# Layer with two gated FFNs, S5 branch, multi-head attention and embedding gate

A Trainium2 kernel in Tile, and a series of changes to it. Each change is traced through the code, then its result is given.

The kernel runs one layer over 1024 tokens: a gated FFN, an S5 state-space branch beside multi-head attention, a gated merge, a second FFN and a gated embedding step, with layer norms between. Most matmul operands are split into a high and a low float32r part, and `mm3` accumulates three products per pair in PSUM; the pools `pup` and `pdn` hold these results. SBUF pools open and close by phase (`f1`, `s5` with `s5p`, `s5z`, `ckp`, `mla`, `f2`) beside `cst`, `wts`, `xts` and `sml`, which stay open throughout. `s5_branch` is a generator that the caller advances with `next(step)` so that its scans interleave with projections, and DRAM tiles such as `zd` and `latd` carry values between phases. Semaphores come from tracked reads and writes of each tile, and a new tile of a tag whose slots are all taken waits until an earlier tile has given up its slot.

## The inputs

The reference program's inputs, by name, type and shape:

~~~text
x: float32 [1, 1024, 1024]
p: float32 [1, 1, 1024, 256]
ffn1_w1: float32 [1, 1024, 2816]
ffn1_w3: float32 [1, 1024, 2816]
ffn1_w2: float32 [1, 2816, 1024]
ln1_g: float32 [1, 1024]
ln1_b: float32 [1, 1024]
w_in: float32 [1, 1024, 3232]
q_norm_g: float32 [1, 384]
kv_norm_g: float32 [1, 256]
w_uq: float32 [1, 384, 8, 96]
w_uk: float32 [1, 256, 8, 64]
w_uv: float32 [1, 256, 8, 64]
w_o_attn: float32 [1, 512, 1024]
ssm_lam_re_f: float32 [1, 32, 64]
ssm_lam_im_f: float32 [1, 32, 64]
ssm_log_dt_f: float32 [1, 32]
ssm_b_re_f: float32 [1, 32, 64, 16]
ssm_b_im_f: float32 [1, 32, 64, 16]
ssm_c_re_f: float32 [1, 32, 16, 64]
ssm_c_im_f: float32 [1, 32, 16, 64]
ssm_lam_re_b: float32 [1, 32, 64]
ssm_lam_im_b: float32 [1, 32, 64]
ssm_log_dt_b: float32 [1, 32]
ssm_b_re_b: float32 [1, 32, 64, 16]
ssm_b_im_b: float32 [1, 32, 64, 16]
ssm_c_re_b: float32 [1, 32, 16, 64]
ssm_c_im_b: float32 [1, 32, 16, 64]
ssm_d: float32 [1, 32, 16]
w_glu: float32 [1, 512, 512]
w_o_ssm: float32 [1, 512, 1024]
w_out: float32 [1, 1024, 1024]
ln2_g: float32 [1, 1024]
ln2_b: float32 [1, 1024]
ffn2_w1: float32 [1, 1024, 2816]
ffn2_w3: float32 [1, 1024, 2816]
ffn2_w2: float32 [1, 2816, 1024]
ln3_g: float32 [1, 1024]
ln3_b: float32 [1, 1024]
ple_w_proj: float32 [1, 256, 1024]
ple_w_gate: float32 [1, 1024, 1024]
ln4_g: float32 [1, 1024]
ln4_b: float32 [1, 1024]
~~~

## The kernel

This version passes the check below.

~~~python
from contextlib import ExitStack
from itertools import chain
import concourse.bass as bass
from concourse import mybir
from concourse.masks import make_identity
from concourse._compat import with_exitstack
F32 = mybir.dt.float32
F32R = mybir.dt.float32r
BF16 = mybir.dt.bfloat16
I32 = mybir.dt.int32
AF = mybir.ActivationFunctionType
ALU = mybir.AluOpType
AX = mybir.AxisListType
PSUM = bass.MemoryType.PSUM
DRAM = bass.MemoryType.DRAM
ALPHA = 2.0 ** 0.25
LN_EPS = 1e-5
RMS_EPS = 1e-6
D = 1024
NF = 22
HEADS = 8
SCALE = 96.0 ** -0.5
CH = 3
HB = 4
RAW = 4
@with_exitstack
def layer_kernel(ctx, tc, A, dbg=None):
    nc = tc.nc
    dbg = dbg or {}
    enter = ctx.enter_context
    V, S, G, PE = nc.vector, nc.scalar, nc.gpsimd, nc.tensor
    cst = enter(tc.tile_pool(name="cst", bufs=1))
    wts = enter(tc.tile_pool(name="wts", bufs=3))
    xts = enter(tc.tile_pool(name="xts", bufs=4))
    sml = enter(tc.tile_pool(name="sml", bufs=4))
    dram = enter(tc.tile_pool(name="dram", bufs=1, space=DRAM))
    pup = enter(tc.tile_pool(name="pup", bufs=2, space=PSUM))
    pdn = enter(tc.tile_pool(name="pdn", bufs=4, space=PSUM))
    idt = cst.tile([128, 128], F32, name="idt")
    make_identity(nc, idt)
    def split(src, hi, lo):
        S.activation(hi, src, AF.Copy)
        V.tensor_tensor(out=lo, in0=src, in1=hi.bitcast(F32), op=ALU.subtract)
    def load_raw(src, n=1024):
        raw = wts.tile([128, n], F32, tag="raw", bufs=RAW, name="raw")
        nc.sync.dma_start(raw, src)
        return raw
    def wload(src, tag="u", pool=None, bufs=None, n=1024):
        pool = pool or wts
        raw = load_raw(src, n)
        hi = pool.tile([128, n], F32R, tag=tag + "h", bufs=bufs, name="whi")
        lo = pool.tile([128, n], F32R, tag=tag + "l", bufs=bufs, name="wlo")
        split(raw, hi, lo)
        return hi, lo
    def mm3(out, pairs):
        n, last = 0, 3 * len(pairs) - 1
        for (ah, al), (bh, bl) in pairs:
            for a, b in ((ah, bh), (ah, bl), (al, bh)):
                PE.matmul(out, lhsT=a, rhs=b, start=(n == 0), stop=(n == last))
                n += 1
    def xtiles():
        hi = [xts.tile([128, 8, 512], F32R, tag="x", name="xhi") for _ in range(2)]
        lo = [xts.tile([128, 8, 512], F32R, tag="x", name="xlo") for _ in range(2)]
        return hi, lo
    def up(ps, w, xT, h):
        wh, wl = w
        mm3(ps, [((wh[:, k * 128:k * 128 + 128], wl[:, k * 128:k * 128 + 128]),
                  (xT[0][h][:, k, :], xT[1][h][:, k, :])) for k in range(8)])
    def up_pair(ps, ws, xT, h):
        for k in range(8):
            ks = slice(k * 128, k * 128 + 128)
            for p, (wh, wl) in zip(ps, ws):
                for i, (a, b) in enumerate(((wh, xT[0]), (wh, xT[1]), (wl, xT[0]))):
                    PE.matmul(p, lhsT=a[:, ks], rhs=b[h][:, k, :],
                              start=(k == 0 and i == 0), stop=(k == 7 and i == 2))
    def ln_params(g, b):
        gt = cst.tile([128, D], F32, tag="lng", name="lng")
        bt = cst.tile([128, D], F32, tag="lnb", name="lnb")
        nc.sync.dma_start(gt, g.to_broadcast([128, D]))
        nc.sync.dma_start(bt, b.to_broadcast([128, D]))
        return gt, bt
    def layer_norm(a, sums, gt, bt, pool, fast=False):
        nm, sq, v, y, rs = [sml.tile([128, 1], F32, tag=f"ln{i}", name=f"ln{i}") for i in range(5)]
        V.tensor_scalar(out=nm, in0=sums[:, 0:1], scalar1=sums[:, 1:2], scalar2=-1.0 / D,
                        op0=ALU.add, op1=ALU.mult)
        scratch = pool.tile([128, 1024], BF16, tag="s", bufs=2, name="scr")
        S.activation(scratch, a, AF.Square, bias=nm, accum_out=sq)
        V.tensor_scalar(out=v, in0=sq, scalar1=1.0 / D, scalar2=LN_EPS, op0=ALU.mult, op1=ALU.add)
        S.activation(sq, v, AF.Sqrt)
        V.reciprocal(y, sq)
        V.tensor_tensor(out=sq, in0=y, in1=y, op=ALU.mult)
        V.tensor_tensor(out=sq, in0=sq, in1=v, op=ALU.mult)
        V.tensor_scalar(out=sq, in0=sq, scalar1=-0.5, scalar2=1.5, op0=ALU.mult, op1=ALU.add)
        V.tensor_tensor(out=rs, in0=y, in1=sq, op=ALU.mult)
        if fast:
            V.scalar_tensor_tensor(out=a, in0=a, scalar=nm, in1=gt, op0=ALU.add, op1=ALU.mult)
            V.scalar_tensor_tensor(out=a, in0=a, scalar=rs, in1=bt, op0=ALU.mult, op1=ALU.add)
            return
        V.tensor_tensor(out=nm, in0=nm, in1=rs, op=ALU.mult)
        S.activation(a, a, AF.Identity, bias=nm, scale=rs)
        G.tensor_tensor(out=a, in0=a, in1=gt, op=ALU.mult)
        V.tensor_tensor(out=a, in0=a, in1=bt, op=ALU.add)
    def transpose_in(a, j, xT, late):
        hi, lo = xT
        h, c = divmod(j, 4)
        cs = slice(c * 128, c * 128 + 128)
        n = 4 if late else 8
        for k0 in range(0, 8, n):
            t = (pdn if late else pup).tile([128, n * 128], F32, tag="dn" if late else "up", name="tln")
            for k in range(n):
                PE.transpose(t[:, k * 128:k * 128 + 128], a[:, (k0 + k) * 128:(k0 + k) * 128 + 128], idt)
            split(t.rearrange("p (k n) -> p k n", k=n), hi[h][:, k0:k0 + n, cs], lo[h][:, k0:k0 + n, cs])
    def norm_in(steps, acc, gt, bt, xT, pool, done=None, lag=2):
        ready = []
        def bring(late):
            j = ready.pop(0)
            transpose_in(acc[j], j, xT, late)
            if done:
                done(j)
        def finish():
            while ready:
                bring(True)
        for j, sums in steps:
            layer_norm(acc[j], sums, gt, bt, pool, j > 5)
            ready.append(j)
            if len(ready) > lag:
                bring(False)
        return finish
    def down(acc, hs, ws, first, last):
        for j in range(8):
            sums = sml.tile([128, 2], F32, tag="sums", name="sums")
            for n in range(2):
                js, ns = slice(j * 128, j * 128 + 128), slice(n * 512, n * 512 + 512)
                p = pdn.tile([128, 512], F32, tag="dn", name="pd")
                mm3(p, [((h[0][:, js], h[1][:, js]), (w[0][:, ns], w[1][:, ns]))
                        for h, w in zip(hs, ws)])
                a = acc[j][:, ns]
                if first or last:
                    V.scalar_tensor_tensor(out=a, in0=a, scalar=ALPHA if first else 1.0, in1=p,
                                           op0=ALU.mult, op1=ALU.add,
                                           accum_out=sums[:, n:n + 1] if last else None)
                else:
                    V.tensor_tensor(out=a, in0=a, in1=p, op=ALU.add)
            yield j, sums
    def ffn(fp, acc, xT, w1, w3, w2, lead=None, between=None, after_first=None):
        cuts = [0, 1] + list(range(1 + CH, NF + 1, CH))
        for c0, c1 in zip(cuts, cuts[1:]):
            hs, ws = [], []
            for m in range(c0, c1):
                a, b = wload(w1[m]), wload(w3[m])
                if m == 0 and lead:
                    lead()
                ws.append(wload(w2[m], "d", fp, CH))
                pa = pup.tile([128, 1024], F32, tag="up", name="pa")
                pb = pup.tile([128, 1024], F32, tag="up", name="pb")
                hh = fp.tile([128, 1024], F32R, tag="hh", bufs=HB, name="hh")
                hl = fp.tile([128, 1024], F32R, tag="hl", bufs=HB, name="hl")
                hs.append((hh, hl))
                for h in range(2):
                    sl = slice(h * 512, h * 512 + 512)
                    if m == 0 and lead:
                        up_pair((pa[:, sl], pb[:, sl]), (a, b), xT, h)
                    else:
                        up(pa[:, sl], a, xT, h)
                        up(pb[:, sl], b, xT, h)
                    if m == 0 and h == 0 and between:
                        between()
                    s = fp.tile([128, 512], F32, tag="s", bufs=2, name="s")
                    S.activation(s, pa[:, sl], AF.Silu)
                    V.scalar_tensor_tensor(out=s, in0=s, scalar=0.5, in1=pb[:, sl],
                                           op0=ALU.mult, op1=ALU.mult)
                    split(s, hh[:, sl], hl[:, sl])
            if c0 == 0 and after_first:
                after_first()
            for step in down(acc, hs, ws, c0 == 0, c1 == NF):
                if c1 == NF:
                    yield step
    def tok(t):
        return t.rearrange("(p j) d -> j p d", j=8)
    gad = dram.tile([8, 128, 1024], F32, name="gad")
    gbd = dram.tile([8, 128, 1024], F32, name="gbd")
    mbd = dram.tile([8, 128, 1024], F32, name="mbd")
    latd = dram.tile([6, 128, 1024], F32, name="latd")
    rmsd = dram.tile([2, 128, 1024], F32, name="rmsd")
    ud = dram.tile([4, 128, 1024], F32, name="ud")
    zd = dram.tile([4, 128, 1024], F32, name="zd")
    def half(state, h):
        for w, p in zip(*state):
            up(p[:, h * 512:h * 512 + 512], w, x1T, h)
    def begin(jobs):
        state = ([wload(A[src][m]) for src, m, _, _ in jobs],
                 [pup.tile([128, 1024], F32, tag="up", name="pg") for _ in jobs])
        half(state, 0)
        return state
    def project(ev, jobs, state=None):
        state = state or begin(jobs)
        half(state, 1)
        for (_, m, func, dst), p in zip(jobs, state[1]):
            o = ev.tile([128, 1024], F32, tag="ev", bufs=2, name="og")
            S.activation(o, p, func)
            nc.sync.dma_start(dst[m], o)
        return o
    gates = ([("w_gb", m, AF.Sigmoid, gbd) for m in range(8)]
             + [("w_ga", m, AF.Sigmoid, gad) for m in range(8)])
    x1d = dram.tile([8, 128, 1024], F32, name="x1d")
    with tc.tile_pool(name="f1", bufs=1, reuse_waits="tile") as fp:
        acc = [fp.tile([128, 1024], F32, tag="acc", bufs=8, name="acc") for _ in range(8)]
        xT = xtiles()
        def load_x():
            for h in range(2):
                for k in range(8):
                    raw = wts.tile([128, 512], F32, tag="raw", bufs=RAW, name="rawx")
                    nc.sync.dma_start(raw, A["xT"][h, :, k, :])
                    split(raw, xT[0][h][:, k, :], xT[1][h][:, k, :])
        ln = []
        def load_acc():
            for j in range(8):
                nc.sync.dma_start(acc[j], tok(A["x"])[j])
            ln.extend(ln_params(A["ln1_g"], A["ln1_b"]))
        def spill(j):
            nc.sync.dma_start(x1d[j], acc[j])
            if "x1" in dbg:
                nc.sync.dma_start(tok(dbg["x1"])[j], acc[j])
        steps = ffn(fp, acc, xT, A["ffn1_w1"], A["ffn1_w3"], A["ffn1_w2"], load_x, None, load_acc)
        first = next(steps)
        x1T = xtiles()
        finish = norm_in(chain([first], steps), acc, *ln, x1T, fp, spill)
        us = [("w_u", m, AF.Copy, ud) for m in range(4)]
        state = begin(us[:2])
        finish()
    def latents(ev, tp):
        ones = tp.tile([128, 128], F32, name="ones")
        G.memset(ones, 1.0)
        for i, (m0, n) in enumerate(((0, 3), (3, 2))):
            ps = [pdn.tile([128, 512], F32, tag="dn", name="pms") for _ in range(2)]
            for m in range(m0, m0 + n):
                o = project(ev, [("w_lat", m, AF.Copy, latd)])
                for h in range(2):
                    sq = tp.tile([128, 512], F32, tag=f"t{h}", name="sq")
                    S.activation(sq, o[:, h * 512:h * 512 + 512], AF.Square)
                    PE.matmul(ps[h], lhsT=ones, rhs=sq, start=(m == m0), stop=(m == m0 + n - 1))
            for h in range(2):
                v = tp.tile([128, 512], F32, tag="t2", name="v")
                s = tp.tile([128, 512], F32, tag="t3", name="s")
                y = tp.tile([128, 512], F32, tag=("Xr", "Xi")[h], name="y")
                V.tensor_scalar(out=v, in0=ps[h], scalar1=1.0 / (128 * n), scalar2=RMS_EPS,
                                op0=ALU.mult, op1=ALU.add)
                S.activation(s, v, AF.Sqrt)
                V.reciprocal(y, s)
                G.tensor_tensor(out=s, in0=y, in1=y, op=ALU.mult)
                G.tensor_tensor(out=s, in0=s, in1=v, op=ALU.mult)
                G.tensor_scalar(out=s, in0=s, scalar1=-0.5, scalar2=1.5, op0=ALU.mult, op1=ALU.add)
                G.tensor_tensor(out=y, in0=y, in1=s, op=ALU.mult)
                nc.sync.dma_start(rmsd[i][:, h * 512:h * 512 + 512], y)
        project(ev, [("w_lat", 5, AF.Copy, latd)])
    def attention(ap, ssm_out):
        Ps, qs, vts, pts = {}, {}, {}, {}
        ap.tile([128, 1024], F32, tag="P", bufs=3, name="P0")
        tab = ap.tile([128, 1024], F32, name="tab")
        kt = [[ap.tile([128, 1024], F32R, name=f"k{e}{i}") for i in range(2)] for e in range(2)]
        nc.sync.dma_start(tab, A["rope"])
        odd = dict(nope=slice(64, 128), plain=slice(32, 64), swap=slice(0, 32), both=slice(0, 64), rows=slice(0, 128))
        even = dict(nope=slice(0, 64), plain=slice(64, 96), swap=slice(96, 128), both=slice(64, 128), rows=slice(0, 96))
        kr = load_raw(latd[5])
        V.tensor_tensor(out=kr, in0=kr, in1=tab, op=ALU.mult)
        for e, R in enumerate((even, odd)):
            r = R["plain"]
            V.tensor_tensor(out=kr[r], in0=kr[r], in1=kr[R["swap"]], op=ALU.add)
            split(kr[r], kt[e][0][r], kt[e][1][r])
        for t in kt[1]:
            G.memset(t[0:32].bitcast(F32), 0.0)
        def values(hd):
            w = wload(A["w_uv"][hd // 4], n=512)
            vt = ap.tile([128, 8, 512], F32R, tag="vt", bufs=1, name="vt")
            for j in range(8):
                p = pdn.tile([128, 512], F32, tag="dn", name="pv")
                js = slice(j * 128, j * 128 + 128)
                mm3(p[:, 0:256], [((ckv[k][0][:, js], ckv[k][1][:, js]),
                                   tuple(t[:, k * 256:k * 256 + 256] for t in w)) for k in range(2)])
                v4 = vt[:, j, :].rearrange("p (a b c) -> p a b c", a=2, b=4)
                split(p[:, 0:256].rearrange("p (a b c) -> p a b c", a=2, b=2),
                      v4[:, :, 0:4:3, :], v4[:, :, 1:3, :])
            vts[hd // 4] = vt
        def keys(pr):
            w = wload(A["w_uk"][pr], n=256)
            p = pup.tile([128, 1024], F32, tag="up", name="pk")
            for h in range(2):
                sl = slice(h * 512, h * 512 + 512)
                mm3(p[:, sl], [(tuple(t[:, k * 128:k * 128 + 128] for t in w),
                                (ckv[k][0][:, sl], ckv[k][1][:, sl])) for k in range(2)])
            for R, d in ((even, kt[0]), (odd, kt[1])):
                r = R["nope"]
                split(p[r], d[0][r], d[1][r])
        def queries(hd):
            e = hd % 2
            R = (even, odd)[e]
            w = wload(A["w_uq"][hd], n=384)
            p = pup.tile([128, 1024], F32, tag="up", name="pq")
            for h in range(2):
                sl = slice(h * 512, h * 512 + 512)
                mm3(p[:, sl], [(tuple(t[:, k * 128:k * 128 + 128] for t in w),
                                (cq[k][0][:, sl], cq[k][1][:, sl])) for k in range(3)])
            qh = ap.tile([128, 1024], F32R, tag="qh", bufs=2, name="qh")
            ql = ap.tile([128, 1024], F32R, tag="ql", bufs=2, name="ql")
            t = ap.tile([128, 1024], F32, tag="qt", bufs=1, name="qt")
            n, b, r = R["nope"], R["both"], R["plain"]
            S.activation(t[b], p[b], AF.Copy)
            split(p[n], qh[n], ql[n])
            G.tensor_tensor(out=t[b], in0=t[b], in1=tab[b], op=ALU.mult)
            V.tensor_tensor(out=t[r], in0=t[r], in1=t[R["swap"]], op=ALU.add)
            S.activation(qh[r], t[r], AF.Copy)
            G.tensor_tensor(out=ql[r], in0=t[r], in1=qh[r].bitcast(F32), op=ALU.subtract)
            if e:
                G.memset(qh[0:32].bitcast(F32), 0.0)
                G.memset(ql[0:32].bitcast(F32), 0.0)
            qs[hd] = qh, ql
        def weights(i):
            hd, n = divmod(i, 8)
            r = (even, odd)[hd % 2]["rows"]
            qh, ql = qs[hd]
            kh, kl = kt[hd % 2]
            cs = slice(n * 128, n * 128 + 128)
            p = pup.tile([128, 1024], F32, tag="up", name="ps")
            for h in range(2):
                sl = slice(h * 512, h * 512 + 512)
                mm3(p[:, sl], [((qh[r, cs], ql[r, cs]), (kh[r, sl], kl[r, sl]))])
            mx = sml.tile([128, 1], F32, tag="mx", name="mx")
            sm = sml.tile([128, 1], F32, tag="sm", name="sm")
            V.reduce_max(mx, p, axis=AX.X)
            V.tensor_scalar(out=mx, in0=mx, scalar1=-SCALE, scalar2=None, op0=ALU.mult)
            P = ap.tile([128, 1024], F32, tag="P", bufs=3, name="P")
            S.activation(P, p, AF.Exp, bias=mx, scale=SCALE, accum_out=sm)
            V.reciprocal(sm, sm)
            G.tensor_scalar(out=P, in0=P, scalar1=sm, scalar2=1.0, op0=ALU.mult, op1=ALU.mult)
            Ps[i] = P
        def turn(i):
            P = Ps.pop(i)
            if i % 2 == 0:
                pts[i // 2] = [[ap.tile([128, 4, 256], F32R, tag=f"pt{b}", bufs=2, name="pt") for b in range(2)]
                               for _ in range(2)]
            cs = slice((i % 2) * 128, (i % 2) * 128 + 128)
            for q in range(2):
                tp = pdn.tile([128, 512], F32, tag="dn", name="tpp")
                for k in range(4):
                    PE.transpose(tp[:, k * 128:k * 128 + 128],
                                 P[:, (q * 4 + k) * 128:(q * 4 + k) * 128 + 128], idt)
                h, l = pts[i // 2][q]
                split(tp.rearrange("p (k n) -> p k n", k=4), h[:, :, cs], l[:, :, cs])
        def mix(i):
            hd, n = divmod(i, 4)
            pr, e = divmod(hd, 2)
            vt, pt = vts[hd // 4], pts.pop(i)
            p = pdn.tile([128, 512], F32, tag="dn", name="pov")
            c0 = (pr % 2) * 256 + e * 128
            for k in range(8):
                for b in range(2):
                    PE.matmul(p[:, 0:256], lhsT=vt[:, k, c0:c0 + 128], rhs=pt[k // 4][b][:, k % 4, :],
                              start=(k == 0 and b == 0), stop=(k == 7 and b == 1))
            o = ap.tile([128, 256], F32, tag="o", bufs=2, name="o")
            r, x = (slice(0, 64), slice(64, 128)) if e == 0 else (slice(64, 128), slice(0, 64))
            S.activation(o[r], p[x, 0:256], AF.Copy)
            V.tensor_tensor(out=o[r], in0=o[r], in1=p[r, 0:256], op=ALU.add)
            cs = slice(n * 256, n * 256 + 256)
            S.activation(Oh[r, pr, cs], o[r], AF.Copy)
            G.tensor_tensor(out=Ol[r, pr, cs], in0=o[r], in1=Oh[r, pr, cs].bitcast(F32), op=ALU.subtract)
        def ahead(i):
            hd, n = divmod(i, 8)
            if i < 64:
                if i and i % 16 == 0:
                    keys(hd // 2)
                weights(i)
                if n == 3 and hd < 7:
                    queries(hd + 1)
        keys(0)
        queries(0)
        ssm_out(ap, (0,))
        for i in range(2):
            ahead(i)
        ssm_out(ap, (1,))
        values(0)
        ssm_out(ap, (2, 3))
        ahead(2)
        Oh, Ol = [xts.tile([128, 4, 1024], F32R, tag="x", name="mx") for _ in range(2)]
        for u in range(32):
            turn(2 * u)
            ahead(2 * u + 3)
            turn(2 * u + 1)
            ahead(2 * u + 4)
            mix(u)
            if u == 15:
                values(4)
        return Oh, Ol
    def slab4(w, i):
        return [tuple(t[:, (i * 4 + k) * 128:(i * 4 + k) * 128 + 128] for t in w) for k in range(4)]
    aside, left = ExitStack(), ExitStack()
    pool = lambda stack, name, **kw: stack.enter_context(
        tc.tile_pool(name=name, bufs=1, reuse_waits="tile", **kw))
    sp = pool(left, "s5")
    s5p = pool(left, "s5p")
    step = s5_branch(tc, A, ud, zd, sp, s5p, dram, pdn, idt)
    next(step)
    project(sp, us[:2], state)
    for u in us[2:]:
        project(sp, [u])
    latents(sp, s5p)
    for t in range(8):
        next(step)
        for _ in range(2 if t else 1):
            project(sp, [gates.pop(0)])
    next(step, None)
    for g in gates:
        project(sp, [g])
    left.close()
    zh, zl, sh, sl_ = [xts.tile([128, 4, 1024], F32R, tag="x", name="zs") for _ in range(4)]
    with tc.tile_pool(name="s5z", bufs=1, reuse_waits="tile") as zp:
        zT = []
        for m in range(4):
            z = zp.tile([128, 1024], F32, tag="zT", bufs=4, name="zT")
            nc.sync.dma_start(z, zd[m])
            split(z, zh[:, m, :], zl[:, m, :])
            zT.append(z)
        gq = zp.tile([128, 5], F32, name="gq")
        nc.sync.dma_start(gq, A["norm_g"])
        lat, rstd = [], []
        for m in range(5):
            t = zp.tile([128, 1024], F32, tag="lat", bufs=5, name="lat")
            nc.sync.dma_start(t, latd[m])
            lat.append(t)
        for i, n in ((0, 3), (1, 2)):
            t = zp.tile([128, 1024], F32, tag="rms", bufs=2, name="rms")
            nc.sync.dma_start(t, rmsd[i])
            rstd += [t] * n
        for m in range(4):
            if m % 2 == 0:
                w = wload(A["w_glu"][m // 2])
            p = pup.tile([128, 1024], F32, tag="up", name="pglu")
            for h in range(2):
                cs = slice(h * 512, h * 512 + 512)
                mm3(p[:, cs], [(wk, (zh[:, k, cs], zl[:, k, cs])) for k, wk in enumerate(slab4(w, m % 2))])
                s = zp.tile([128, 512], F32, tag="sg", bufs=2, name="sg")
                S.activation(s, p[:, cs], AF.Sigmoid)
                V.tensor_tensor(out=s, in0=s, in1=zT[m][:, cs], op=ALU.mult)
                split(s, sh[:, m, cs], sl_[:, m, cs])
        ckp = pool(aside, "ckp", side="right")
        ca, cb = [xts.tile([128, 4, 1024], F32R, tag="x", name="mx") for _ in range(2)]
        ckl = ckp.tile([128, 2, 1024], F32R, name="ckl")
        cq = [(ca[:, k, :], cb[:, k, :]) for k in range(3)]
        ckv = [(ca[:, 3, :], ckl[:, 0, :]), (cb[:, 3, :], ckl[:, 1, :])]
        for i in (3, 4, 0, 1, 2):
            V.scalar_tensor_tensor(out=lat[i], in0=lat[i], scalar=gq[:, i:i + 1], in1=rstd[i],
                                   op0=ALU.mult, op1=ALU.mult)
            split(lat[i], *(cq + ckv)[i])
    def ssm_out(mp, ms):
        for mm in ms:
            w = wload(A["w_o_ssm"][mm])
            for m in (2 * mm, 2 * mm + 1):
                o = mp.tile([128, 1024], F32, tag="P", bufs=3, name="mb")
                nc.sync.dma_start(o, gbd[m])
                p = pup.tile([128, 1024], F32, tag="up", name="pyb")
                for h in range(2):
                    sl = slice(h * 512, h * 512 + 512)
                    mm3(p[:, sl], [(wk, (sh[:, k, sl], sl_[:, k, sl])) for k, wk in enumerate(slab4(w, m % 2))])
                    V.tensor_tensor(out=o[:, sl], in0=o[:, sl], in1=p[:, sl], op=ALU.mult)
                nc.sync.dma_start(mbd[m], o)
    mp = pool(left, "mla")
    Oh, Ol = attention(mp, ssm_out)
    left.close()
    aside.close()
    with tc.tile_pool(name="f2", bufs=1, reuse_waits="tile") as fp:
        acc = [fp.tile([128, 1024], F32, tag="acc", bufs=8, name="acc") for _ in range(8)]
        for j in range(8):
            nc.sync.dma_start(acc[j], x1d[j])
        gt, bt = ln_params(A["ln2_g"], A["ln2_b"])
        mg = []
        def merge(m, w, hs, ws):
            ws.append(wload(A["w_out"][m], "d", fp, CH))
            if m % 4 == 0:
                mg[:] = [xts.tile([128, 4, 1024], F32, tag="x", name="mg") for _ in range(2)]
                for t, src in zip(mg, (mbd, gad)):
                    for i in range(4):
                        nc.sync.dma_start(t[:, i, :], src[m + i])
            mb, ga = [t[:, m % 4, :] for t in mg]
            hh = fp.tile([128, 1024], F32R, tag="hh", bufs=HB, name="mh")
            hl = fp.tile([128, 1024], F32R, tag="hl", bufs=HB, name="ml")
            hs.append((hh, hl))
            p = pup.tile([128, 1024], F32, tag="up", name="pya")
            for h in range(2):
                sl = slice(h * 512, h * 512 + 512)
                mm3(p[:, sl], [(wk, (Oh[:, k, sl], Ol[:, k, sl])) for k, wk in enumerate(slab4(w, m % 2))])
                t = fp.tile([128, 512], F32, tag="s", bufs=2, name="mt")
                V.tensor_tensor(out=t, in0=ga[:, sl], in1=p[:, sl], op=ALU.mult)
                G.tensor_tensor(out=t, in0=t, in1=mb[:, sl], op=ALU.add)
                split(t, hh[:, sl], hl[:, sl])
        def mix():
            todo = None
            for c0, c1 in ((0, 2), (2, 5), (5, 8)):
                hs, ws = [], []
                for m in range(c0, c1):
                    if m % 2 == 0:
                        w = wload(A["w_o_attn"][m // 2])
                    merge(m, w, hs, ws)
                if todo:
                    for step in down(acc, *todo, c0 == 2, False):
                        pass
                todo = hs, ws
            yield from down(acc, *todo, False, True)
        def keep(name):
            if name in dbg:
                return lambda j: nc.sync.dma_start(tok(dbg[name])[j], acc[j])
        steps = mix()
        first = next(steps)
        x2T = xtiles()
        finish = norm_in(chain([first], steps), acc, gt, bt, x2T, fp, keep("x2"))
        gt, bt = ln_params(A["ln3_g"], A["ln3_b"])
        steps = ffn(fp, acc, x2T, A["ffn2_w1"], A["ffn2_w3"], A["ffn2_w2"], None, finish)
        first = next(steps)
        x3T = xtiles()
        finish = norm_in(chain([first], steps), acc, gt, bt, x3T, fp, keep("x3"))
        gt, bt = ln_params(A["ln4_g"], A["ln4_b"])
        pT = [wload(A["pT"][k], "h", fp, HB) for k in range(2)]
        sums4 = []
        for n in range(2):
            ns = slice(n * 512, n * 512 + 512)
            wg = [wload(A["ple_w_gate"][n, i], "d", fp, CH) if i < CH else wload(A["ple_w_gate"][n, i])
                  for i in range(4)]
            wp = wload(A["ple_w_proj"][n])
            for j in range(8):
                if n == 0 and j == 4:
                    finish()
                h, c = divmod(j, 4)
                cs, js = slice(c * 128, c * 128 + 128), slice(j * 128, j * 128 + 128)
                p = pdn.tile([128, 512], F32, tag="dn", name="pgate")
                mm3(p, [((x3T[0][h][:, k, cs], x3T[1][h][:, k, cs]),
                         tuple(w[:, (k % 2) * 512:(k % 2) * 512 + 512] for w in wg[k // 2]))
                        for k in range(8)])
                q = pdn.tile([128, 512], F32, tag="dn", name="pproj")
                mm3(q, [((pT[k][0][:, js], pT[k][1][:, js]),
                         tuple(w[:, k * 512:k * 512 + 512] for w in wp)) for k in range(2)])
                s = fp.tile([128, 512], F32, tag="s", bufs=2, name="gs")
                S.activation(s, p, AF.Sigmoid)
                V.tensor_tensor(out=s, in0=s, in1=q, op=ALU.mult)
                if n == 0:
                    sums4.append(sml.tile([128, 2], F32, tag="sums4", bufs=8, name="sums4"))
                V.scalar_tensor_tensor(out=acc[j][:, ns], in0=acc[j][:, ns], scalar=ALPHA, in1=s,
                                       op0=ALU.mult, op1=ALU.add, accum_out=sums4[j][:, n:n + 1])
                if n == 1:
                    layer_norm(acc[j], sums4[j], gt, bt, fp, j > 5)
                    nc.sync.dma_start(tok(A["out"])[j], acc[j])
MAGIC = 12582912.0
def s5_branch(tc, A, ud, zd, keep, pool, dram, pdn, idt):
    nc = tc.nc
    V, S, G, PE = nc.vector, nc.scalar, nc.gpsimd, nc.tensor
    MUL, ADD, SUB = ALU.mult, ALU.add, ALU.subtract
    def tile(shape, tag, bufs=1, dt=F32):
        return pool.tile([128] + shape, dt, tag=tag, bufs=bufs, name=tag)
    def load(name, shape):
        t = tile(shape, name)
        nc.sync.dma_start(t, A[name])
        return t
        cr, ci = load("c_re", [32, 16]), load("c_im", [32, 16])
    slots, room = {}, []
    def t32(name):
        if name not in slots:
            if not room:
                t = tile([16, 32], ("t2", "t3", "Xr")[len(slots) // 16])
                room.extend(t[:, i, :] for i in range(16))
            slots[name] = room.pop()
        return slots[name]
    def tt(out, a, b, op, eng=G):
        eng.tensor_tensor(out=out, in0=a, in1=b, op=op)
    def ts(out, a, s1, op0, s2=None, op1=None, eng=G):
        if op1 is None:
            eng.tensor_scalar(out=out, in0=a, scalar1=s1, scalar2=None, op0=op0)
        else:
            eng.tensor_scalar(out=out, in0=a, scalar1=s1, scalar2=s2, op0=op0, op1=op1)
    def stt(out, a, s, b, op0, op1, eng=G):
        if eng is V:
            V.scalar_tensor_tensor(out=out, in0=a, scalar=s, in1=b, op0=op0, op1=op1)
            return
        w = pool.tile([128, 32], F32, tag="w", bufs=2, name="w")
        G.tensor_scalar(out=w, in0=a, scalar1=s, scalar2=None, op0=op0)
        G.tensor_tensor(out=out, in0=w, in1=b, op=op1)
    def horner(out, x, coef, eng=G):
        ts(out, x, coef[-1], MUL, eng=eng)
        for c in coef[-2::-1]:
            stt(out, out, c, x, ADD, MUL, eng)
    def exp(out, x):
        q, r, p, z = t32("eq"), t32("er"), t32("ep"), t32("ez")
        ei = pool.tile([128, 32], I32, tag="ei", bufs=1, name="ei")
        ts(z, x, -120.0, ALU.max, 89.0, ALU.min, eng=V)
        ts(q, z, 1.4426950408889634, MUL, MAGIC, ADD, eng=V)
        ts(q, q, MAGIC, SUB, eng=V)
        stt(r, q, -0.693145751953125, z, MUL, ADD, V)
        stt(r, q, -1.4286068203094172e-06, r, MUL, ADD, V)
        horner(p, r, [1.0, 1 / 2, 1 / 6, 1 / 24, 1 / 120, 1 / 720, 1 / 5040], V)
        ts(p, p, 1.0, ADD, eng=V)
        ts(q, q, 127.0, ADD, 0.0, ALU.max, eng=V)
        ts(q, q, 8388608.0, MUL, eng=V)
        V.tensor_copy(ei, q)
        tt(out, p, ei.bitcast(F32), MUL, V)
    q, r, p, z = t32("q"), t32("r"), t32("p"), t32("z")
    def floor_half(out, x):
        ts(out, x, 0.5, MUL, -0.25, ADD)
        ts(out, out, MAGIC, ADD)
        ts(out, out, MAGIC, SUB)
    def sincos(sn, cs, x):
        ts(q, x, 0.6366197723675814, MUL, MAGIC, ADD)
        ts(q, q, MAGIC, SUB)
        stt(r, q, -1.5703125, x, MUL, ADD)
        stt(r, q, -4.8375129699707031e-4, r, MUL, ADD)
        stt(r, q, -7.5497899548918821e-8, r, MUL, ADD)
        tt(z, r, r, MUL)
        s0, c0, b0, h0 = t32("s0"), t32("c0"), t32("b0"), t32("h0")
        p2 = t32("p2")
        horner(p, z, [-1 / 6, 1 / 120, -1 / 5040, 1 / 362880], V)
        stt(s0, p, 1.0, r, ADD, MUL, V)
        horner(p2, z, [-1 / 2, 1 / 24, -1 / 720, 1 / 40320, -1 / 3628800], V)
        ts(c0, p2, 1.0, ADD, eng=V)
        floor_half(h0, q)
        stt(b0, h0, -2.0, q, MUL, ADD)
        floor_half(z, h0)
        stt(h0, z, -2.0, h0, MUL, ADD)
        ts(h0, h0, -2.0, MUL, 1.0, ADD)
        ts(q, b0, -1.0, MUL, 1.0, ADD)
        tt(p, s0, q, MUL)
        tt(r, c0, b0, MUL)
        tt(p, p, r, ADD)
        tt(sn, p, h0, MUL)
        tt(p2, c0, q, MUL, V)
        tt(s0, s0, b0, MUL, V)
        tt(p2, p2, s0, SUB, V)
        tt(cs, p2, h0, MUL, V)
    def cmul(outr, outi, a, b, tmp, eng=G):
        tt(outr, a[0], b[0], MUL, eng)
        tt(tmp, a[1], b[1], MUL, eng)
        tt(outr, outr, tmp, SUB, eng)
        tt(outi, a[0], b[1], MUL, eng)
        tt(tmp, a[1], b[0], MUL, eng)
        tt(outi, outi, tmp, ADD, eng)
    cr, ci = load("c_re", [32, 16]), load("c_im", [32, 16])
    lr, li, ld = t32("lr"), t32("li"), t32("ld")
    for t, name in ((lr, "lam_re"), (li, "lam_im"), (ld, "log_dt")):
        nc.sync.dma_start(t, A[name])
    dt, mag, sn, cs = t32("dt"), t32("mag"), t32("sn"), t32("cs")
    Lr, Li, fr, fi = t32("Lr"), t32("Li"), t32("fr"), t32("fi")
    x1, x2, x3, ang = t32("x1"), t32("x2"), t32("x3"), t32("ang")
    den, num, r8 = t32("den"), t32("num"), tile([32], "r8")
    exp(dt, ld)
    tt(ang, li, dt, MUL)
    sincos(sn, cs, ang)
    tt(x1, lr, dt, MUL, V)
    exp(mag, x1)
    tt(r8, mag, mag, MUL, V)
    tt(r8, r8, r8, MUL, V)
    tt(r8, r8, r8, MUL, V)
    tt(x1, lr, lr, MUL, V)
    tt(x2, li, li, MUL, V)
    tt(den, x1, x2, ADD, V)
    V.reciprocal(den, den)
    tt(Lr, mag, cs, MUL, V)
    tt(Li, mag, sn, MUL, V)
    ts(num, Lr, -1.0, ADD, eng=V)
    tt(x1, num, lr, MUL, V)
    tt(x2, Li, li, MUL, V)
    tt(fr, x1, x2, ADD, V)
    tt(fr, fr, den, MUL, V)
    tt(x1, Li, lr, MUL, V)
    tt(x2, num, li, MUL, V)
    tt(fi, x1, x2, SUB, V)
    tt(fi, fi, den, MUL, V)
    def bc(t, n):
        return t[:, :, None].to_broadcast([128, 32, n])
    bigs = {V: tile([32, 16], "v1"), G: tile([32, 16], "v2")}
    def tmp(n, eng=G):
        return bigs[eng][:, :, 0:n]
    br, bi = tile([32, 16], "bb_re"), tile([32, 16], "bb_im")
    rb = (tile([32, 16], "Vr", 2), tile([32, 16], "Vi", 2))
    nc.sync.dma_start(rb[0], A["b_re"])
    nc.sync.dma_start(rb[1], A["b_im"])
    cmul(br, bi, (bc(fr, 16), bc(fi, 16)), rb, tmp(16, V), V)
    Pr, Pi = tile([32, 9], "t0"), tile([32, 9], "t1")
    V.memset(Pr[:, :, 0], 1.0)
    V.memset(Pi[:, :, 0], 0.0)
    V.tensor_copy(Pr[:, :, 1], Lr)
    V.tensor_copy(Pi[:, :, 1], Li)
    for n in (1, 2, 4):
        cmul(Pr[:, :, n + 1:2 * n + 1], Pi[:, :, n + 1:2 * n + 1],
             (Pr[:, :, 1:n + 1], Pi[:, :, 1:n + 1]), (bc(Pr[:, :, n], n), bc(Pi[:, :, n], n)), tmp(n, V), V)
    PV = [tile([32, 8], f"PV{i}") for i in range(2)]
    PW = [tile([32, 8], f"PW{i}") for i in range(2)]
    def by_dir(t, d):
        return t.rearrange("p (g d) n -> p g d n", d=2)[:, :, d, :]
    for i, src in enumerate((Pr, Pi)):
        f, b = by_dir(src, 0), by_dir(src, 1)
        V.tensor_copy(by_dir(PV[i], 0), f[:, :, 0:8])
        V.tensor_copy(by_dir(PV[i], 1), b[:, :, 0:8][:, :, ::-1])
        V.tensor_copy(by_dir(PW[i], 0), f[:, :, 1:9][:, :, ::-1])
        V.tensor_copy(by_dir(PW[i], 1), b[:, :, 1:9])
    x4 = t32("x4")
    def normed(a, b):
        tt(x3, a, a, MUL)
        tt(x4, b, b, MUL)
        tt(x3, x3, x4, ADD)
        ts(x3, x3, -0.5, MUL, 1.5, ADD)
        tt(a, a, x3, MUL)
        tt(b, b, x3, MUL)
    wa, wb = (t32("war"), t32("wai")), (t32("wbr"), t32("wbi"))
    cmul(*wa, (cs, sn), (cs, sn), x3)
    cmul(*wb, wa, wa, x3)
    cmul(*wa, wb, wb, x3)
    normed(*wa)
    T1, T2 = (tile([32, 16], "T1r"), tile([32, 16], "T1i")), (tile([32, 8], "T2r"), tile([32, 8], "T2i"))
    for T, n in ((T1, 16), (T2, 8)):
        G.memset(T[0][:, :, 0], 1.0)
        G.memset(T[1][:, :, 0], 0.0)
        m = 1
        while m < n:
            cmul(T[0][:, :, m:2 * m], T[1][:, :, m:2 * m], (T[0][:, :, 0:m], T[1][:, :, 0:m]),
                 (bc(wa[0], m), bc(wa[1], m)), tmp(m))
            cmul(*wb, wa, wa, x3)
            wa, wb = wb, wa
            m *= 2
    eye = load("eye16", [16])
    dsk = load("ssm_d", [8])
    kd = dram.tile([8, 64, 240], F32, name="kd")
    def gen(t):
        ss = slice(4 * t, 4 * t + 4)
        B4 = [128, 4, 8, 16]
        def x(a):
            return a[:, ss, :, None].to_broadcast(B4)
        def y(a):
            return a[:, ss, None, :].to_broadcast(B4)
        g1, g2 = tile([4, 8, 16], "v1"), tile([4, 8, 16], "v2")
        Vr, Vi = tile([4, 8, 16], "Vr", 2), tile([4, 8, 16], "Vi", 2)
        cmul(Vr, Vi, (x(PV[0]), x(PV[1])), (y(cr), y(ci)), g1, V)
        V.tensor_scalar(out=Vi, in0=Vi, scalar1=-1.0, scalar2=None, op0=MUL)
        Wr, Wi = tile([4, 8, 16], "Wr"), tile([4, 8, 16], "Wi")
        cmul(Wr, Wi, (x(PW[0]), x(PW[1])), (y(br), y(bi)), g1, V)
        WT = []
        for w, tag in ((Wr, "WTr"), (Wi, "WTi")):
            ps = pdn.tile([128, 512], F32, tag="dn", name="pw")
            for s in range(4):
                PE.transpose(ps[:, s * 128:s * 128 + 128], w[:, s].rearrange("p a b -> p (a b)"), idt)
            o = tile([4, 128], tag, 2)
            S.activation(o, ps.rearrange("p (s n) -> p s n", s=4), AF.Copy)
            WT.append(o)
        Vf = [v.rearrange("p s a b -> p s (a b)") for v in (Vr, Vi)]
        bd = [tile([4, 32], "bdr"), tile([4, 32], "bdi")]
        for src, o in zip((br, bi), bd):
            G.memset(o, 0.0)
            V.tensor_copy(o[0:64, :, 0:16], src[0:64, ss, :])
            V.tensor_copy(o[64:128, :, 16:32], src[64:128, ss, :])
        pk = pdn.tile([128, 512], F32, tag="dn", name="pkx")
        for g in range(2):
            r = slice(32 * g, 32 * g + 32)
            f, b = 2 * g, 2 * g + 1
            for i in range(2):
                PE.matmul(pk[r, 0:128], lhsT=bd[i][:, b, :], rhs=Vf[i][:, b, :], start=(i == 0), stop=(i == 1))
            for i in range(2):
                PE.matmul(pk[r, 256:384], lhsT=bd[i][:, f, :], rhs=Vf[i][:, f, :], start=(i == 0), stop=(i == 1))
        K = tile([240], "K")
        S.activation(K[0:64, 0:128], pk[0:64, 0:128], AF.Copy)
        S.activation(K[0:64, 128:240], pk[0:64, 272:384], AF.Copy)
        c = slice(112, 128)
        tt(K[0:64, c], K[0:64, c], pk[0:64, 256:272], ADD, V)
        V.scalar_tensor_tensor(out=K[0:64, c], in0=eye[0:64, :], scalar=dsk[0:64, t:t + 1], in1=K[0:64, c],
                               op0=MUL, op1=ADD)
        nc.sync.dma_start(kd[t], K[0:64, :])
        M = tile([4, 128], "M", 2)
        for i in range(8):
            nc.sync.dma_start(M[i * 16:i * 16 + 16],
                              kd[t].rearrange("(g c) e -> c g e", c=16)[:, :, (7 - i) * 16:(7 - i) * 16 + 128])
        C_, S_ = tile([4, 8, 16], "Cw"), tile([4, 8, 16], "Sw")
        cmul(C_, S_, (x(T2[0]), x(T2[1])), (y(T1[0]), y(T1[1])), g2, G)
        CS = [o.rearrange("p s a b -> p s (a b)") for o in (C_, S_)]
        return Vf, WT, M, CS
    def scan(t, ops):
        Vf, WT, M, (C_, S_) = ops
        E = []
        for i in range(2):
            e = pdn.tile([128, 512], F32, tag="dn", name="pe")
            ev = e.rearrange("p (s n) -> p s n", s=4)
            for s in range(4):
                for a in range(2):
                    u = U[:, 4 * t + 2 * (s // 2) + a, :]
                    PE.matmul(ev[64 * a:64 * a + 64, s, :], lhsT=WT[i][:, s, 64 * a:64 * a + 64],
                              rhs=u if s % 2 == 0 else u[:, ::-1], start=True, stop=True)
            E.append(ev)
        t1, t2, t3, t4 = [tile([4, 128], f"t{i}") for i in range(4)]
        h, b = slice(1, 128), slice(0, 127)
        for o in (t1, t3):
            G.memset(o[:, :, 0], 0.0)
        tt(t1[:, :, h], E[0][:, :, b], C_[:, :, h], MUL, V)
        tt(t2[:, :, h], E[1][:, :, b], S_[:, :, h], MUL, V)
        tt(t1[:, :, h], t1[:, :, h], t2[:, :, h], ADD, G)
        tt(t3[:, :, h], E[1][:, :, b], C_[:, :, h], MUL, V)
        tt(t4[:, :, h], E[0][:, :, b], S_[:, :, h], MUL, V)
        tt(t3[:, :, h], t3[:, :, h], t4[:, :, h], SUB, G)
        X = x1, x3 = tile([4, 128], "Xr"), tile([4, 128], "Xi")
        for o, d in ((x1, t1), (x3, t3)):
            for s in range(4):
                V.tensor_tensor_scan(out=o[:, s, :], data0=r8[:, 4 * t + s:4 * t + s + 1].to_broadcast([128, 128]),
                                     data1=d[:, s, :], initial=0.0, op0=MUL, op1=ADD)
        tt(t1, x1, C_, MUL, V)
        tt(t2, x3, S_, MUL, V)
        tt(t3, x3, C_, MUL, V)
        tt(t4, x1, S_, MUL, V)
        tt(X[0], t1, t2, SUB, G)
        tt(X[1], t3, t4, ADD, G)
        return X
    def read_out(t, ops, X):
        Vf, _, M, _ = ops
        yp = [pdn.tile([128, 512], F32, tag="dn", name="py") for _ in range(2)]
        for g in range(4):
            o = yp[g % 2][:, (g // 2) * 128:(g // 2) * 128 + 128]
            PE.matmul(o, lhsT=M[:, g, :], rhs=U[:, 4 * t + g, :], start=True, stop=False)
            r = slice(64 * (g % 2), 64 * (g % 2) + 64)
            n = 0
            for d in range(2):
                s = 2 * (g // 2) + d
                for i in range(2):
                    n += 1
                    x = X[i][r, s, :]
                    PE.matmul(o, lhsT=Vf[i][r, s, :], rhs=x if d == 0 else x[:, ::-1], start=False, stop=(n == 4))
        z = tile([2, 2, 128], "zo")
        for a in range(2):
            S.activation(z[:, :, a, :], yp[a][:, 0:256].rearrange("p (g n) -> p g n", g=2), AF.Gelu_apprx_tanh)
        for j in range(8):
            nc.sync.dma_start(zv[t // 2, j][:, 4 * (t % 2):4 * (t % 2) + 4, :],
                              z[j * 16:j * 16 + 16].rearrange("p g a n -> p (g a) n"))
    U = keep.tile([128, 32, 128], F32, name="U")
    yield
    uv = ud.rearrange("b (g c) (j k) -> b j c g k", c=16, j=8)
    zv = zd.rearrange("b (g c) (j k) -> b j c g k", c=16, j=8)
    for b in range(4):
        for j in range(8):
            nc.sync.dma_start(U[j * 16:j * 16 + 16, 8 * b:8 * b + 8, :], uv[b, j])
    ops = gen(0)
    for t in range(8):
        X = scan(t, ops)
        nxt = gen(t + 1) if t < 7 else None
        yield
        read_out(t, ops, X)
        ops = nxt
def pack(inputs):
    import numpy as np
    a = {k: np.asarray(v) for k, v in inputs.items()}
    out = {}
    def slab(w):
        k, m = w.shape
        return w.reshape(k // 128, 128, m // 128, 128).transpose(2, 1, 0, 3).reshape(m // 128, 128, k)
    def slab2(w):
        t = slab(w)
        m, _, k = t.shape
        return t.reshape(m // 2, 2, 128, k).transpose(0, 2, 1, 3).reshape(m // 2, 128, 2 * k)
    def rows2(w):
        k, n = w.shape
        return w.reshape(k // 256, 2, 128, n).transpose(0, 2, 1, 3).reshape(k // 256, 128, 2 * n)
    x = a["x"][0]
    out["x"] = x
    out["xT"] = x.reshape(128, 2, 4, 8, 128).transpose(1, 4, 3, 2, 0).reshape(2, 128, 8, 512)
    out["pT"] = a["p"][0, 0].reshape(128, 8, 2, 128).transpose(2, 3, 1, 0).reshape(2, 128, 1024)
    for f in ("ffn1", "ffn2"):
        out[f + "_w1"], out[f + "_w3"] = slab(a[f + "_w1"][0]), slab(a[f + "_w3"][0])
        out[f + "_w2"] = a[f + "_w2"][0].reshape(NF, 128, 1024)
    for i in range(1, 5):
        out[f"ln{i}_g"], out[f"ln{i}_b"] = a[f"ln{i}_g"], a[f"ln{i}_b"]
    w = a["w_in"][0]
    kr = w[:, 640:672]
    ks = np.concatenate([kr[:, 16:], kr[:, :16]], 1)
    out["w_lat"] = slab(np.concatenate([w[:, :640], ks, kr, kr, ks], 1))
    out["w_u"] = slab(w[:, 672:1184])
    out["w_ga"], out["w_gb"] = slab(w[:, 1184:2208]), slab(w[:, 2208:3232])
    out["norm_g"] = np.concatenate([a["q_norm_g"][0], a["kv_norm_g"][0]]).reshape(5, 128).T
    uq = a["w_uq"][0]
    cols = []
    for h in range(HEADS):
        n, r = uq[:, h, :64], uq[:, h, 64:]
        s = np.concatenate([r[:, 16:], r[:, :16]], 1)
        cols += [n, r, s] if h % 2 == 0 else [s, r, n]
    out["w_uq"] = slab(np.concatenate(cols, 1))
    out["w_uk"] = slab(a["w_uk"][0].reshape(256, 512))
    uv = a["w_uv"][0].reshape(256, 512)
    out["w_uv"] = np.concatenate([rows2(uv[:, :256]), rows2(uv[:, 256:])])
    for n in ("w_glu", "w_o_ssm", "w_o_attn"):
        out[n] = slab2(a[n][0])
    out["w_out"] = a["w_out"][0].reshape(8, 128, 1024)
    g = a["ple_w_gate"][0]
    out["ple_w_gate"] = np.stack([rows2(g[:, :512]), rows2(g[:, 512:])])
    g = a["ple_w_proj"][0]
    out["ple_w_proj"] = np.concatenate([rows2(g[:, :512]), rows2(g[:, 512:])])
    def lanes(name):
        t = np.stack([a[f"ssm_{name}_f"][0], a[f"ssm_{name}_b"][0]])
        return t.reshape((2, 16, 2) + t.shape[2:])
    for n in ("lam_re", "lam_im"):
        out[n] = lanes(n).transpose(2, 3, 1, 0).reshape(128, 32)
    t = lanes("log_dt")[..., None]
    out["log_dt"] = np.repeat(t, 64, axis=3).transpose(2, 3, 1, 0).reshape(128, 32)
    for n in ("b_re", "b_im"):
        out[n] = lanes(n).transpose(2, 3, 1, 0, 4).reshape(128, 32, 16)
    for n in ("c_re", "c_im"):
        out[n] = lanes(n).transpose(2, 4, 1, 0, 3).reshape(128, 32, 16)
    d = a["ssm_d"][0].reshape(8, 64).T
    out["ssm_d"] = np.concatenate([d, d])
    out["eye16"] = np.tile(np.eye(16, dtype=np.float32), (8, 1))
    f32 = np.float32
    inv = np.power(f32(10000.0), -np.arange(0, 32, 2, dtype=f32) / f32(32))
    pos = np.arange(1024, dtype=f32).reshape(128, 8).T.reshape(1024)
    ang = inv[:, None] * pos[None, :]
    c, s = np.cos(ang), np.sin(ang)
    c, s = np.concatenate([c, c]), np.concatenate([-s, s])
    out["rope"] = np.concatenate([s, c, c, s])
    return {k: np.ascontiguousarray(v) for k, v in out.items()}
def kernel(**inputs):
    import concourse.bacc as _bacc
    import concourse.tile as _tile
    from concourse.bass_utils import run_bass_kernel_spmd as _run
    nc = _bacc.Bacc("TRN2", target_bir_lowering=False, num_devices=1)
    arrays, aps = {}, {}
    for name, a in pack(inputs).items():
        arrays[f"in_{name}_dram"] = a
        aps[name] = nc.dram_tensor(f"in_{name}_dram", a.shape, mybir.dt.from_np(a.dtype),
                                   kind="ExternalInput").ap()
    aps["out"] = nc.dram_tensor("out_0_dram", (1024, 1024), F32, kind="ExternalOutput").ap()
    with _tile.TileContext(nc, schedule_with_timeline_sim=True) as tc:
        layer_kernel(tc, aps)
    r = _run(nc, [arrays], core_ids=[0])
    return r.results[0]["out_0_dram"].reshape(1, 1024, 1024)
~~~

## The check

Each version is built for the chip and then run in the instruction-level simulator with its race detector on. The run must end, and the outputs must be finite and agree with the reference within bounds. A version can fail by a data race (a PSUM bank conflict among them), a semaphore race, a deadlock, NaN or inf, wrong values, a read of memory that it has not written, or a refusal by the build. The simulator fills memory that was never written with NaN and refuses most reads of bytes that still belong to an earlier tile. Tile gives a tile its slot at its first write; tiles of one tag take their slots in the order in which the code first writes them, while other ready work may be reordered; a deadlock over slots is found when the kernel is built.

## Change 1, to the kernel above

~~~diff
--- before.py
+++ after.py
@@ -557,15 +557,10 @@
         t = tile(shape, name)
         nc.sync.dma_start(t, A[name])
         return t
-        cr, ci = load("c_re", [32, 16]), load("c_im", [32, 16])
-    slots, room = {}, []
-    def t32(name):
-        if name not in slots:
-            if not room:
-                t = tile([16, 32], ("t2", "t3", "Xr")[len(slots) // 16])
-                room.extend(t[:, i, :] for i in range(16))
-            slots[name] = room.pop()
-        return slots[name]
+    lr, li, ld = load("lam_re", [32]), load("lam_im", [32]), load("log_dt", [32])
+    cr, ci = load("c_re", [32, 16]), load("c_im", [32, 16])
+    def t32(tag):
+        return tile([32], tag)
     def tt(out, a, b, op, eng=G):
         eng.tensor_tensor(out=out, in0=a, in1=b, op=op)
     def ts(out, a, s1, op0, s2=None, op1=None, eng=G):
@@ -637,14 +632,10 @@
         tt(outi, a[0], b[1], MUL, eng)
         tt(tmp, a[1], b[0], MUL, eng)
         tt(outi, outi, tmp, ADD, eng)
-    cr, ci = load("c_re", [32, 16]), load("c_im", [32, 16])
-    lr, li, ld = t32("lr"), t32("li"), t32("ld")
-    for t, name in ((lr, "lam_re"), (li, "lam_im"), (ld, "log_dt")):
-        nc.sync.dma_start(t, A[name])
     dt, mag, sn, cs = t32("dt"), t32("mag"), t32("sn"), t32("cs")
     Lr, Li, fr, fi = t32("Lr"), t32("Li"), t32("fr"), t32("fi")
     x1, x2, x3, ang = t32("x1"), t32("x2"), t32("x3"), t32("ang")
-    den, num, r8 = t32("den"), t32("num"), tile([32], "r8")
+    den, num, r8 = t32("den"), t32("num"), t32("r8")
     exp(dt, ld)
     tt(ang, li, dt, MUL)
     sincos(sn, cs, ang)
~~~

The change gives each `t32` name its own 32-column tile in place of a slice of shared `t2`, `t3` and `Xr` tiles, and loads `lam_re`, `lam_im` and `log_dt` under their own tags. Two things are to be checked: whether repeated `t32` calls in `exp` take a tag only after its earlier tile's last use, and whether `s5p` with the added tags fits SBUF beside the other open pools.

`exp` takes `eq`, `er`, `ep` and `ez` and is called for `dt` and then for `mag`. Each tag has one buffer. The first call's last reads end with `tt(out, p, ei.bitcast(F32), MUL, V)`, and its result lies in `dt`, under another tag. The second call's tiles wait only for reads that come earlier in the code, so this place holds.

In KiB per partition, `cst` takes 8.5, `wts` 16 + 24 = 40, `xts` 64, `sml` 1.25 (40 slots padded to 32 bytes) and `s5` 8 for `ev` plus 16 for `U`: 137.75. The Trainium skill's SBUF page gives 224 − 16, about 208 usable, which leaves about 70 KiB, or about 71,800 bytes.

Before the change `s5p` holds 29 slots of 2,048 bytes, six of 1,024 and 3,104 bytes of small tiles: 68,640. The diff adds 35 tags of 128 bytes, 32 of them `t32` names and three loads. `t2`, `t3` and `Xr` stay at 2,048 bytes for `latents` and `scan`. The sum, 68,640 + 4,480 = 73,120 bytes, exceeds the space, so the build cannot place `s5p`.

Verdict: the build refuses it.

Result: the version was refused by the build.

~~~text
ValueError: Not enough space for pool "s5p" with 71.40625 kb per partition, max_allocated=0 in MemoryType.SB. There was 70.09375 kb per partition left
  Pool allocated at kernel.py:396
  line 917, in kernel: layer_kernel(tc, aps)
~~~

## Change 2, to the kernel above

~~~diff
--- before.py
+++ after.py
@@ -38,6 +38,8 @@
     pdn = enter(tc.tile_pool(name="pdn", bufs=4, space=PSUM))
     idt = cst.tile([128, 128], F32, name="idt")
     make_identity(nc, idt)
+    ones = cst.tile([128, 128], F32, name="ones")
+    G.memset(ones, 1.0)
     def split(src, hi, lo):
         S.activation(hi, src, AF.Copy)
         V.tensor_tensor(out=lo, in0=src, in1=hi.bitcast(F32), op=ALU.subtract)
@@ -177,31 +179,6 @@
                     yield step
     def tok(t):
         return t.rearrange("(p j) d -> j p d", j=8)
-    gad = dram.tile([8, 128, 1024], F32, name="gad")
-    gbd = dram.tile([8, 128, 1024], F32, name="gbd")
-    mbd = dram.tile([8, 128, 1024], F32, name="mbd")
-    latd = dram.tile([6, 128, 1024], F32, name="latd")
-    rmsd = dram.tile([2, 128, 1024], F32, name="rmsd")
-    ud = dram.tile([4, 128, 1024], F32, name="ud")
-    zd = dram.tile([4, 128, 1024], F32, name="zd")
-    def half(state, h):
-        for w, p in zip(*state):
-            up(p[:, h * 512:h * 512 + 512], w, x1T, h)
-    def begin(jobs):
-        state = ([wload(A[src][m]) for src, m, _, _ in jobs],
-                 [pup.tile([128, 1024], F32, tag="up", name="pg") for _ in jobs])
-        half(state, 0)
-        return state
-    def project(ev, jobs, state=None):
-        state = state or begin(jobs)
-        half(state, 1)
-        for (_, m, func, dst), p in zip(jobs, state[1]):
-            o = ev.tile([128, 1024], F32, tag="ev", bufs=2, name="og")
-            S.activation(o, p, func)
-            nc.sync.dma_start(dst[m], o)
-        return o
-    gates = ([("w_gb", m, AF.Sigmoid, gbd) for m in range(8)]
-             + [("w_ga", m, AF.Sigmoid, gad) for m in range(8)])
     x1d = dram.tile([8, 128, 1024], F32, name="x1d")
     with tc.tile_pool(name="f1", bufs=1, reuse_waits="tile") as fp:
         acc = [fp.tile([128, 1024], F32, tag="acc", bufs=8, name="acc") for _ in range(8)]
@@ -225,12 +202,29 @@
         first = next(steps)
         x1T = xtiles()
         finish = norm_in(chain([first], steps), acc, *ln, x1T, fp, spill)
-        us = [("w_u", m, AF.Copy, ud) for m in range(4)]
-        state = begin(us[:2])
-        finish()
+    gad = dram.tile([8, 128, 1024], F32, name="gad")
+    gbd = dram.tile([8, 128, 1024], F32, name="gbd")
+    mbd = dram.tile([8, 128, 1024], F32, name="mbd")
+    latd = dram.tile([6, 128, 1024], F32, name="latd")
+    rmsd = dram.tile([2, 128, 1024], F32, name="rmsd")
+    ud = dram.tile([4, 128, 1024], F32, name="ud")
+    zd = dram.tile([4, 128, 1024], F32, name="zd")
+    def project(ev, jobs, between=None):
+        ws = [wload(A[src][m]) for src, m, _, _ in jobs]
+        ps = [pup.tile([128, 1024], F32, tag="up", name="pg") for _ in jobs]
+        os = [ev.tile([128, 1024], F32, tag="ev", bufs=2, name="og") for _ in jobs]
+        for h in range(2):
+            for w, p in zip(ws, ps):
+                up(p[:, h * 512:h * 512 + 512], w, x1T, h)
+            if h == 0 and between:
+                between()
+        for (_, m, func, dst), p, o in zip(jobs, ps, os):
+            S.activation(o, p, func)
+            nc.sync.dma_start(dst[m], o)
+        return os[0]
+    gates = ([("w_gb", m, AF.Sigmoid, gbd) for m in range(8)]
+             + [("w_ga", m, AF.Sigmoid, gad) for m in range(8)])
     def latents(ev, tp):
-        ones = tp.tile([128, 128], F32, name="ones")
-        G.memset(ones, 1.0)
         for i, (m0, n) in enumerate(((0, 3), (3, 2))):
             ps = [pdn.tile([128, 512], F32, tag="dn", name="pms") for _ in range(2)]
             for m in range(m0, m0 + n):
@@ -399,9 +393,10 @@
     s5p = pool(left, "s5p")
     step = s5_branch(tc, A, ud, zd, sp, s5p, dram, pdn, idt)
     next(step)
-    project(sp, us[:2], state)
-    for u in us[2:]:
-        project(sp, [u])
+    us = [("w_u", m, AF.Copy, ud) for m in range(4)]
+    project(sp, us[:2], finish)
+    project(sp, us[2:])
+    next(step)
     latents(sp, s5p)
     for t in range(8):
         next(step)
@@ -557,15 +552,10 @@
         t = tile(shape, name)
         nc.sync.dma_start(t, A[name])
         return t
-        cr, ci = load("c_re", [32, 16]), load("c_im", [32, 16])
-    slots, room = {}, []
-    def t32(name):
-        if name not in slots:
-            if not room:
-                t = tile([16, 32], ("t2", "t3", "Xr")[len(slots) // 16])
-                room.extend(t[:, i, :] for i in range(16))
-            slots[name] = room.pop()
-        return slots[name]
+    lr, li, ld = load("lam_re", [32]), load("lam_im", [32]), load("log_dt", [32])
+    cr, ci = load("c_re", [32, 16]), load("c_im", [32, 16])
+    def t32(tag):
+        return tile([32], tag)
     def tt(out, a, b, op, eng=G):
         eng.tensor_tensor(out=out, in0=a, in1=b, op=op)
     def ts(out, a, s1, op0, s2=None, op1=None, eng=G):
@@ -611,11 +601,10 @@
         stt(r, q, -7.5497899548918821e-8, r, MUL, ADD)
         tt(z, r, r, MUL)
         s0, c0, b0, h0 = t32("s0"), t32("c0"), t32("b0"), t32("h0")
-        p2 = t32("p2")
-        horner(p, z, [-1 / 6, 1 / 120, -1 / 5040, 1 / 362880], V)
-        stt(s0, p, 1.0, r, ADD, MUL, V)
-        horner(p2, z, [-1 / 2, 1 / 24, -1 / 720, 1 / 40320, -1 / 3628800], V)
-        ts(c0, p2, 1.0, ADD, eng=V)
+        horner(p, z, [-1 / 6, 1 / 120, -1 / 5040, 1 / 362880])
+        stt(s0, p, 1.0, r, ADD, MUL)
+        horner(p, z, [-1 / 2, 1 / 24, -1 / 720, 1 / 40320, -1 / 3628800])
+        ts(c0, p, 1.0, ADD)
         floor_half(h0, q)
         stt(b0, h0, -2.0, q, MUL, ADD)
         floor_half(z, h0)
@@ -626,10 +615,10 @@
         tt(r, c0, b0, MUL)
         tt(p, p, r, ADD)
         tt(sn, p, h0, MUL)
-        tt(p2, c0, q, MUL, V)
-        tt(s0, s0, b0, MUL, V)
-        tt(p2, p2, s0, SUB, V)
-        tt(cs, p2, h0, MUL, V)
+        tt(p, c0, q, MUL)
+        tt(r, s0, b0, MUL)
+        tt(p, p, r, SUB)
+        tt(cs, p, h0, MUL)
     def cmul(outr, outi, a, b, tmp, eng=G):
         tt(outr, a[0], b[0], MUL, eng)
         tt(tmp, a[1], b[1], MUL, eng)
@@ -829,13 +818,14 @@
             nc.sync.dma_start(zv[t // 2, j][:, 4 * (t % 2):4 * (t % 2) + 4, :],
                               z[j * 16:j * 16 + 16].rearrange("p g a n -> p (g a) n"))
     U = keep.tile([128, 32, 128], F32, name="U")
+    ops = gen(0)
     yield
     uv = ud.rearrange("b (g c) (j k) -> b j c g k", c=16, j=8)
     zv = zd.rearrange("b (g c) (j k) -> b j c g k", c=16, j=8)
     for b in range(4):
         for j in range(8):
             nc.sync.dma_start(U[j * 16:j * 16 + 16, 8 * b:8 * b + 8, :], uv[b, j])
-    ops = gen(0)
+    yield
     for t in range(8):
         X = scan(t, ops)
         nxt = gen(t + 1) if t < 7 else None
~~~

The change passes `finish` into a rewritten `project` under the `s5` pools, moves `ones` to `cst`, gives each `t32` name its own tile, puts more of `sincos` on GpSimd, and runs `gen(0)` before the first `yield`. Two things are to be checked: whether `acc` still holds its rows when `finish` reads them, and whether `s5p` with its separate `t32` tiles fits SBUF.

`norm_in` runs with `lag=2`, so six rows are transposed and spilled inside the `f1` block and rows 6 and 7 remain in `ready`. `finish` now reads `acc[6]` and `acc[7]` from inside `project`, after that block has ended and `s5` and `s5p` have been opened in its space. Whether those rows are intact is left open here, since the count below gives `s5p` no place.

In KiB per partition, `cst` with `ones` takes 9, `wts` 40, `xts` 64, `sml` 1.25 and `s5` 24: 138.25. Of the about 208 that the Trainium skill's SBUF page leaves usable, about 71,300 bytes remain.

`s5p` in the starting kernel takes 68,640 bytes; moving `ones` out leaves 68,128. The diff keeps `lr, li, ld = t32("lr"), t32("li"), t32("ld")` and also loads `lam_re`, `lam_im` and `log_dt` under their own tags. Without `p2` there are 34 new `t32` tags and three load tags, 37 × 128 = 4,736 bytes. The total of 72,864 bytes is about 1,600 too many, so the build stops at `s5p`.

Verdict: the build refuses it.

Result: the version was refused by the build.

~~~text
ValueError: Not enough space for pool "s5p" with 71.15625 kb per partition, max_allocated=0 in MemoryType.SB. There was 69.59375 kb per partition left
  Pool allocated at kernel.py:390
  line 916, in kernel: layer_kernel(tc, aps)
~~~

## Change 3, to the kernel above

~~~diff
--- before.py
+++ after.py
@@ -677,10 +677,10 @@
     rb = (tile([32, 16], "Vr", 2), tile([32, 16], "Vi", 2))
     nc.sync.dma_start(rb[0], A["b_re"])
     nc.sync.dma_start(rb[1], A["b_im"])
-    cmul(br, bi, (bc(fr, 16), bc(fi, 16)), rb, tmp(16, V), V)
+    cmul(br, bi, (bc(fr, 16), bc(fi, 16)), rb, tmp(16), G)
     Pr, Pi = tile([32, 9], "t0"), tile([32, 9], "t1")
-    V.memset(Pr[:, :, 0], 1.0)
-    V.memset(Pi[:, :, 0], 0.0)
+    G.memset(Pr[:, :, 0], 1.0)
+    G.memset(Pi[:, :, 0], 0.0)
     V.tensor_copy(Pr[:, :, 1], Lr)
     V.tensor_copy(Pi[:, :, 1], Li)
     for n in (1, 2, 4):
~~~

The change moves the `cmul` that forms `br` and `bi`, with its scratch, and the memsets of column 0 of `Pr` and `Pi` from the Vector engine to GpSimd. Two things are to be checked: whether the scratch `v2` is free of other live values while that `cmul` runs, and whether the GpSimd writes of `br`, `bi`, `Pr` and `Pi` are ordered before the Vector engine reads them.

`tmp(16)` returns `bigs[G][:, :, 0:16]`, the tile of tag `v2`. No earlier line writes it: the GpSimd branch of `stt` uses tag `w`, and `sincos` works in `t32` slices. Inside `cmul`, each product in `tmp` is read by the `SUB` or `ADD` that follows before the next use. The later users are the `T1` and `T2` products, also on GpSimd through `tmp(m)`, and then `g2` in `gen`, a new tile that waits for this one's release. The scratch therefore holds one live value at a time.

The operands `fr`, `fi` and `rb` are in SBUF, which GpSimd can read. `br` and `bi` are next read by the Vector `cmul` that forms `Wr` and `Wi` and by `V.tensor_copy` into `bd`. Column 0 of `Pr` and `Pi` is read by the Vector copies into `PV`. Each is a tracked write followed by a read on another engine, so a semaphore wait orders it. `Pr` and `Pi` are the first tiles of `t0` and `t1`, so their memsets find free slots. Both places hold, with the same products and sums as before.

Verdict: it passes the check.

Result: the version passed the check.

## Change 4, to the kernel above

~~~diff
--- before.py
+++ after.py
@@ -644,7 +644,7 @@
     dt, mag, sn, cs = t32("dt"), t32("mag"), t32("sn"), t32("cs")
     Lr, Li, fr, fi = t32("Lr"), t32("Li"), t32("fr"), t32("fi")
     x1, x2, x3, ang = t32("x1"), t32("x2"), t32("x3"), t32("ang")
-    den, num, r8 = t32("den"), t32("num"), tile([32], "r8")
+    den, num, r8 = t32("den"), t32("num"), t32("r8")
     exp(dt, ld)
     tt(ang, li, dt, MUL)
     sincos(sn, cs, ang)
~~~

The change takes `r8` from `t32`, as a slice of a shared packed tile, where it had a tile and tag of its own. Two things are to be checked: whether the three packed tiles `t2`, `t3` and `Xr` have room for every `t32` name, and whether the packed tile holding `r8` can keep its slot until the last `tensor_tensor_scan` in `scan` has read it.

Each packed tile has 16 slices. The names from `q` to `x1` fill the one of tag `t2`; `x2`, `x3`, `ang`, `den` and `num` open the one of tag `t3`, and `r8` is its sixth name. `x4` fills it, and `war` to `wbi` go into `Xr`. That is 36 names for 48 slices, so there is room.

`t3` has one slot. `scan` reads `r8` as `data0` of `V.tensor_tensor_scan` for `t` = 0 to 7, so the packed tile holds that slot until `scan(7)`.

`latents` comes first. Its `s`, tag `t3`, is to be written by `S.activation(s, v, AF.Sqrt)` and waits for the packed tile. The first `v` keeps the only `t2` slot, because that activation must still read it, and the next `v` waits behind it. In `scan(0)` the variable `t3` has tag `t2` and `t4` has tag `t3`; both queue behind these tiles. `t4` is subtracted into `t3`, which is `data1` of the scan that reads `r8`. So `s` waits for the packed tile, the packed tile for the scans, the scans for tiles behind `v` and `s`, and nothing advances.

Verdict: it deadlocks.

Result: the version deadlocked.

~~~text
DeadlockException: Deadlock detected!
Tile lng_12614 (needed by I-12616, InstDMACopy from kernel.py::79) is waiting for a slot of tag 'lng' (without tag= or offset=, a tile's tag is its name) of pool 'cst' (bufs=1); all of that tag's slots are held by lng_11500.
Tile lnb_12615 (needed by I-12617, InstDMACopy from kernel.py::80) is waiting for a slot of tag 'lnb' (without tag= or offset=, a tile's tag is its name) of pool 'cst' (bufs=1); all of that tag's slots are held by lnb_11501.
Tile Vr_5938 (needed by I-5940, InstTensorTensor from kernel.py::570) is waiting for a slot of tag 'Vr' (without tag= or offset=, a tile's tag is its name) of pool 's5p' (bufs=2); all of that tag's slots are held by Vr_5609, Vr_5728.
[cut]
~~~
